# A change to a kernel

A Trainium2 kernel in raw Bass. Each change is traced through the code before it is run; then its result is given, and at the end why.

## The inputs

From the reference program:

~~~python
D_MODEL = 1024
BATCH = 1
SEQ = 1024
DEPTH = 1
DEC_BATCH = 8
DEC_SEQ = 4
PAST_LEN = 256
PAGE_SIZE = 128
N_META = 16
ATT_WIDTH = D_MODEL // 2
POOL_WIDTH = D_MODEL - ATT_WIDTH
N_ATT_HEADS = 4
HEAD_DIM = ATT_WIDTH // N_ATT_HEADS
QK_DIM = HEAD_DIM // 2
ROPE_DIM = QK_DIM // 4
ROPE_THETA = 500000.0
POOL_WINDOWS = (2, 4, 8, 16)
N_POOL_GROUPS = len(POOL_WINDOWS)
POOL_GROUP_DIM = POOL_WIDTH // N_POOL_GROUPS
POOL_STATE = max(POOL_WINDOWS) - 1
IN_WIDTH = 3 * ATT_WIDTH + POOL_WIDTH
N_KEYS = 128
N_EXPERTS = N_KEYS * N_KEYS
PEER_HEADS = 8
PEER_QDIM = 256
PEER_HALF = PEER_QDIM // 2
PEER_TOPK = 16
PEER_BLOCK = 128
Q_BLOCK = 128
EPS = 1e-6
NEG = -1e30
kernel_name = 'hymba_diffattn_pool_peer_step'
_drawn_inputs = setup_inputs
def setup_inputs(seed: int = 0) -> dict:
    key = jax.random.key(seed)
    ks = jax.random.split(key, 26)
    f32 = jnp.float32
    n_pages = PAST_LEN // PAGE_SIZE
    n_pool = (DEC_BATCH * n_pages * 5) // 4
    nrm = lambda k, s, sc: jax.random.normal(k, s, f32) * sc
    gain = lambda k, s: 1.0 + 0.05 * jax.random.normal(k, s, f32)
    perm = jax.random.permutation(ks[5], n_pool)[:DEC_BATCH * n_pages]
    return {
        'x_prompt': nrm(ks[0], (BATCH, SEQ, D_MODEL), 1.0),
        'x_sample': nrm(ks[1], (DEC_BATCH, DEC_SEQ, D_MODEL), 1.0),
        'cache_k': nrm(ks[2], (DEPTH, n_pool, PAGE_SIZE, N_ATT_HEADS, 2 * QK_DIM), 1.0),
        'cache_v': nrm(ks[3], (DEPTH, n_pool, PAGE_SIZE, N_ATT_HEADS, HEAD_DIM), 1.0),
        'state_pool': nrm(ks[4], (DEPTH, DEC_BATCH, POOL_STATE, POOL_WIDTH), 1.0),
        'page_table': perm.reshape(DEC_BATCH, n_pages).astype(jnp.int32),
        'meta_tokens': nrm(ks[6], (N_META, D_MODEL), 1.0),
        'norm1_g': gain(ks[7], (DEPTH, D_MODEL)),
        'w_in': nrm(ks[8], (DEPTH, D_MODEL, IN_WIDTH), D_MODEL ** -0.5),
        'q_norm_g': gain(ks[9], (DEPTH, QK_DIM)),
        'k_norm_g': gain(ks[10], (DEPTH, QK_DIM)),
        'lambda_q1': nrm(ks[11], (DEPTH, QK_DIM), 0.1),
        'lambda_k1': nrm(ks[12], (DEPTH, QK_DIM), 0.1),
        'lambda_q2': nrm(ks[13], (DEPTH, QK_DIM), 0.1),
        'lambda_k2': nrm(ks[14], (DEPTH, QK_DIM), 0.1),
        'subln_g': gain(ks[15], (DEPTH, HEAD_DIM)),
        'w_pool': nrm(ks[16], (DEPTH, N_POOL_GROUPS, POOL_GROUP_DIM, POOL_GROUP_DIM), POOL_GROUP_DIM ** -0.5),
        'b_pool': nrm(ks[17], (DEPTH, N_POOL_GROUPS, POOL_GROUP_DIM), 0.02),
        'pool_scale': gain(ks[18], (DEPTH, POOL_WIDTH)),
        'w_out': nrm(ks[19], (DEPTH, D_MODEL, D_MODEL), D_MODEL ** -0.5),
        'norm2_g': gain(ks[20], (DEPTH, D_MODEL)),
        'w_query': nrm(ks[21], (DEPTH, D_MODEL, PEER_HEADS * PEER_QDIM), D_MODEL ** -0.5),
        'sub_keys': nrm(ks[22], (DEPTH, PEER_HEADS, 2, N_KEYS, PEER_HALF), PEER_HALF ** -0.5),
        'w_u': nrm(ks[23], (DEPTH, N_EXPERTS, D_MODEL), D_MODEL ** -0.5),
        'w_v': nrm(ks[24], (DEPTH, N_EXPERTS, D_MODEL), 0.3),
    }
def setup_inputs(seed=0):
    import zlib
    import numpy as np
    out = dict(_drawn_inputs(seed))
    spreads = {}
    factors = {'b_pool': 3.407}
    for name, (base, spread) in spreads.items():
        noise = np.random.default_rng([zlib.crc32(name.encode()), seed]).standard_normal(out[name].shape)
        drawn = base * np.exp(spread * noise) if base else spread * noise
        out[name] = __import__('jax').numpy.asarray(drawn.astype(out[name].dtype))
    for name, factor in factors.items():
        out[name] = (out[name] * factor).astype(out[name].dtype)
    return out
~~~

## The kernel

This version passes the check below. Parts that the changes do not touch are left out, as marked.

~~~python
import math
from contextlib import ExitStack
import concourse.bass as bass
from concourse import mybir
import numpy as np
F32 = mybir.dt.float32
BF16 = mybir.dt.bfloat16
I32 = mybir.dt.int32
U32 = mybir.dt.uint32
ALU = mybir.AluOpType
ACT = mybir.ActivationFunctionType
AX = mybir.AxisListType
P = 128
D = 1024
DC = D // P
ATT = 512
HEADS = 4
QK = 64
# ... lines 19 to 21 left out
META = 16
SEQ = 1024
SEQS = 8
NEW = 4
PAST = 256
PAGE = 128
PAGES = PAST // PAGE
TILES = 9
LAST = TILES - 1
TAIL = META + SEQ - LAST * P
ROWS8 = TAIL + SEQS * NEW
KEYS = LAST * P
KTW = KEYS + ROWS8
WINDOWS = (2, 4, 8, 16)
STATE = 15
PH = 8
NK = 128
TOPK = 16
GROUPS = 2 * PH
PICKS = PH * TOPK
# ... lines 42 to 44 left out
LAM_INIT = 0.8 - 0.6 * math.exp(-0.3 * 0)
SLOTS = 5
GRP = 4
# ... lines 48 to 83 stand in the diff
    def __call__(self, sem, more=1):
        self.count[sem] = self.count.get(sem, 0) + more
        return self.count[sem]
    def settle(self):
        for sem, n in self.count.items():
            self.eng.sem_inc(sem, -n)
        self.count = {}
def build(nc, x, xT, g1T, w_in, gqk, cs, mt, mst, state, w_pool, b_poolT, scaleT, wqT, skT, g2T, g2b, lams,
          rows01, w_out, subT, mask, mext, msam, ktc, vc, pages, wuv, iota,
          y_all, k_all, v_all, p_last, state_old):
    with ExitStack() as ctx:
        def sb(name, n, dt=F32):
            return ctx.enter_context(nc.sbuf_tensor(name, [P, n], dt))
        def pb(name, n):
# ... lines 98 to 103 stand in the diff
        KT = sb("KT", HEADS * KTW)
        V = sb("V", TILES * ATT)
        work = sb("work", 4096)
        h2c = sb("h2c", D)
        g2w = sb("g2w", D)
        maskw = sb("maskw", 512)
# ... lines 110 to 116 left out
        idx_n = sb("idx_n", PICKS, I32)
        idx_c = sb("idx_c", PICKS, I32)
        gate_n = sb("gate_n", PICKS)
        gate_c = sb("gate_c", PICKS)
        dots = sb("dots", SLOTS)
# ... lines 122 to 125 left out
        pt = sb("pt", SEQS * PAGES, I32)
# ... lines 127 to 129 left out
        ring = [big1[:, 8192 + 2048 * i:8192 + 2048 * (i + 1)] for i in range(4)] + [slot5[:, :]]
        att = maskw
        w_route = big2[:, :].rearrange("p (c n) -> p c n", c=DC)
        KT3 = KT[:, :].rearrange("p (h n) -> p h n", h=HEADS)
# ... lines 134 to 151 left out
        e0, e1, aT, x1n = (work[:, a:a + 1024] for a in (0, 1024, 2048, 3072))
        scores = work[:, 0:2048].rearrange("p (g n) -> p g n", g=GROUPS)
# ... lines 154 to 156 left out
        qT = qpw[:, 0:512].rearrange("p (h n) -> p h n", h=HEADS)
# ... lines 158 to 162 left out
        tpos = qpw[:, 896:1024].bitcast(U32).rearrange("p (h k) -> p h k", h=PH)
# ... lines 164 to 176 stand in the diff
        eps = col(36)
# ... lines 178 to 182 left out
        ss2, rs2, r2 = col(60), col(61), col(62)
        gsum, grec = col(64, 8), col(72, 8)
        snm, ssum, src, scoef = col(80), col(81), col(82), col(83)
# ... lines 186 to 188 left out
        Y = pb("Y", 1024)
        S0 = pb("S0", 1024)
        S1 = pb("S1", 1024)
        T = pb("T", 512)
        O = pb("O", 512)
        S = [S0, S1]
# ... lines 195 to 200 stand in the diff
        c_act = sem("c_act")
# ... lines 202 to 224 left out
        stored = sem("stored")
# ... lines 226 to 241 left out
        x1n_free = sem("x1n_free")
# ... lines 243 to 245 left out
        s_free = sem("s_free")
        s_ready = sem("s_ready")
        nm_ready, exp_ready = sem("nm_ready"), sem("exp_ready")
        a_ready, a_used = sem("a_ready"), sem("a_used")
        t_free, t_ready = sem("t_free"), sem("t_ready")
        t_evac = sem("t_evac")
        o_ready, o_free = sem("o_ready"), sem("o_free")
# ... lines 253 to 256 left out
        x1_ready, x1_sq = sem("x1_ready"), sem("x1_sq")
# ... lines 258 to 266 stand in the diff
        slot_free = [sem(f"slot_free{s}") for s in range(SLOTS)]
        landed = [sem(f"landed{s}") for s in range(SLOTS)]
        dot_ready = sem("dot_ready")
        diag_ready = sem("diag_ready")
        y_ready = sem("y_ready")
        y_free = sem("y_free")
# ... lines 273 to 279 stand in the diff
        @block.sync
        def _(sp):
# ... lines 282 to 336 left out
            def a_load(t):
                sp.wait_ge(a_over, n(a_over))
                sp.dma_start(mask_sb, mask[t]).then_inc(mask_in, 16)
# ... lines 340 to 360 stand in the diff
                sp.dma_start(y_all[t][0:r, :], (aT if r == P else e0)[0:r, :]).then_inc(stored, 16)
# ... lines 362 to 373 stand in the diff
        def _(pool):
# ... lines 375 to 391 left out
            def head(par):
                pool.wait_ge(xT_in[par], n(xT_in[par], 16))
                v = hxT[par].rearrange("p (c n) -> p c n", c=DC)
                pool.tensor_tensor(v, v, hg1.unsqueeze(2).to_broadcast([P, DC, P]), ALU.mult).then_inc(pool_own, 1)
                pool.wait_ge(pool_own, n(pool_own))
                pool.sem_inc(xg_ready, 1)
# ... lines 398 to 401 left out
            head(0)
            pool.sem_inc(head_over, 1)
            n.settle()
            def gather(r, steps):
# ... lines 406 to 417 stand in the diff
            gather(ROWSF, PICKS // 2)
        @block.tensor
        def _(pe):
            n = Counter(pe)
            def head(par, first=False, last=False):
# ... lines 423 to 518 left out
            def values(h, u, last):
                if u == 0:
                    pe.wait_ge(t_evac, n(t_evac, 3 if last else 2))
                    pe.sem_inc(a_used, 1)
                    if h == 0:
# ... lines 524 to 571 stand in the diff
                pe.wait_ge(t_free, n(t_free))
                for h in range(HEADS):
                    mm = pe.transpose(T[:, h * P:(h + 1) * P], att[:, h * P:(h + 1) * P], ident[:, :])
                mm.then_inc(t_ready, 1)
            def project(u):
                c, m = divmod(u, 2)
                if u == 0:
                    pe.wait_ge(t_evac, n(t_evac))
                    pe.wait_ge(s_free, n(s_free))
                lhs = aT[:, c * P:(c + 1) * P] if c < HEADS else pyT[:, c - HEADS, :]
                mm = pe.matmul(S0[:, m * 512:(m + 1) * 512], lhs, w_out_sb[:, c, m * 512:(m + 1) * 512],
                               start=(c == 0), stop=(c == DC - 1), skip_group_check=True)
                if u == 2 * DC - 1:
                    mm.then_inc(proj_ready, 1)
# ... lines 586 to 593 left out
            def route(u):
                q, c = divmod(u, DC)
                if u == 0:
                    pe.wait_ge(t_evac, n(t_evac, 2))
                    pe.wait_ge(s_free, n(s_free))
                mm = pe.matmul(route_bank[q], aT[:, c * P:(c + 1) * P], w_route[:, c, q * 512:(q + 1) * 512],
# ... lines 600 to 607 stand in the diff
                    for m in at.head(k, at.flip, h):
# ... lines 609 to 615 stand in the diff
                            if k == s + 2 * i + 1:
                                sample_scores(GRP * g + i)
                            if k == s + 12 + 2 * i + 1:
                                sample_values(GRP * g + i)
                        if k == s + 10:
# ... lines 621 to 633 stand in the diff
                    pe.wait_ge(h2_ready, n(h2_ready))
                    for m in range(2):
                        mm = pe.matmul(Y[:, m * 512:(m + 1) * 512], ident[:, :], x1n[:, m * 512:(m + 1) * 512],
# ... lines 637 to 643 stand in the diff
                                   ring[s][0:r, D + m * 512:D + (m + 1) * 512],
# ... lines 645 to 660 stand in the diff
        def _(act):
# ... lines 662 to 668 left out
            def head(par, t):
                act.wait_ge(x_in[par], n(x_in[par], 16))
                act.activation(hx[par], hx[par], ACT.Square, accum_out=ss1).then_inc(act_own, 1)
                act.wait_ge(act_own, n(act_own))
                act.activation(rs1, ss1, ACT.Sqrt, scale=1.0 / D, bias=eps).then_inc(sq_ready, 1)
                act.wait_ge(r1_ready, n(r1_ready))
                act.wait_ge(qk_free, n(qk_free))
                for q in range(4):
                    act.wait_ge(z_ready, n(z_ready))
                    dst = [hqk[par][:, 0:512], hqk[par][:, 512:1024], V3[:, t, :], hp[par]][q]
                    act.activation(dst, zbank[q], ACT.Copy, scale=rs1).then_inc(act_own, 1)
                    act.wait_ge(act_own, n(act_own))
                    act.sem_inc(z_free, 1)
                    if q == 1:
                        act.sem_inc(qk_raw, 1)
                    if q == 2:
                        act.wait_ge(ss16_ready, n(ss16_ready))
                        act.activation(rs16, ss16, ACT.Sqrt, scale=1.0 / QK, bias=eps).then_inc(rs16_ready, 1)
                act.sem_inc(p_ready, 1)
                act.sem_inc(v_store, 1)
                act.wait_ge(qTp_ready, n(qTp_ready))
                act.activation(hqp[par][:, 0:512], qTp, ACT.Copy).then_inc(act_own, 1)
                act.wait_ge(act_own, n(act_own))
                act.sem_inc(qTp_free, 1)
                act.sem_inc(qp_store, 1)
                act.wait_ge(dTp_ready, n(dTp_ready))
                act.activation(hdT, dTp, ACT.Copy).then_inc(dT_ready, 1)
# ... lines 696 to 706 left out
            def exps(c, last):
# ... lines 708 to 710 left out
                if last:
                    act.activation([ex0, ex1][c], [ex0, ex1][c], ACT.Exp, scale=-1.0, bias=nm[:, c:c + 1],
                                   accum_out=sums[:, 2 + c:3 + c]).then_inc(act_own, 1)
                act.wait_ge(act_own, n(act_own, 2 if last else 1))
                if c == 1:
                    act.sem_inc(exp_ready, 1)
            def evac(dst, src):
                act.wait_ge(t_ready, n(t_ready))
                act.activation(dst, src, ACT.Copy).then_inc(act_own, 1)
# ... lines 720 to 727 stand in the diff
                    for m in at.head(k, at.flip, h):
                        if h == 0 and m == 0:
                            act.wait_ge(y_stored, n(y_stored))
# ... lines 731 to 742 stand in the diff
                                           ACT.Copy).then_inc(act_own, 1)
                            act.activation(PT[0:ROWS8, 2, :], T[0:ROWS8, 2 * P:3 * P], ACT.Copy).then_inc(act_own, 1)
                            act.wait_ge(act_own, n(act_own, 2))
# ... lines 746 to 766 left out
                for q in range(4):
                    if k == at.take[q]:
# ... lines 769 to 773 left out
                        act.wait_ge(act_own, n(act_own))
                        act.sem_inc(sc_ready, 1)
                        if q == 3:
                            act.sem_inc(s_free, 1)
                if k == at.gate + 1:
# ... lines 779 to 786 stand in the diff
                act.activation(amp[0:r, s:s + 1], gel[0:r, s:s + 1], ACT.Copy, scale=gate_c[0:r, k:k + 1])\
                    .then_inc(act_own, 1)
                act.wait_ge(act_own, n(act_own))
# ... lines 790 to 805 stand in the diff
        def _(dve):
# ... lines 807 to 812 left out
            dve.sem_inc(kTp_free, 1)
# ... lines 814 to 822 stand in the diff
            dve.wait_ge(c_dve, n(c_dve, 9 * 16))
            for i in range(2):
                dve.tensor_tensor_reduce(out=att[:, i * 128:i * 128 + QK], in0=att[:, i * 128:i * 128 + QK],
                                         in1=att[:, i * 128 + QK:(i + 1) * 128], scale=1.0, scalar=0.0,
                                         op0=ALU.mult, op1=ALU.add, accum_out=lamt[:, i:i + 1]).then_inc(dve_own, 1)
# ... lines 828 to 929 left out
            def combine(part, last):
# ... lines 931 to 943 left out
                else:
                    dve.scalar_tensor_tensor(e0, e0, rc[:, 0:1], e1, ALU.mult, ALU.add).then_inc(dve_own, 1)
                    if last:
                        dve.scalar_tensor_tensor(ex0, ex0, rc[:, 0:1], ex1, ALU.mult, ALU.add).then_inc(dve_own, 1)
                    dve.wait_ge(dve_own, n(dve_own, 2 if last else 1))
                    dve.sem_inc(a_ready, 1)
            def sample(k, g, s):
# ... lines 951 to 998 stand in the diff
                        if i == 0:
# ... lines 1000 to 1020 stand in the diff
                    dve.max(values[:, g, lo:lo + 8], source[:, g, :]).then_inc(dve_own, 1)
                dve.wait_ge(dve_own, n(dve_own, m))
                for g in which:
                    dve.max_index(indices[:, g, lo:lo + 8], values[:, g, lo:lo + 8], source[:, g, :])\
# ... lines 1025 to 1046 left out
            def top_part(q, u):
# ... lines 1048 to 1075 left out
                if u == 9:
                    lookup(pick2, posb, 1, q)
                    dve.scalar_tensor_tensor(pick1[:, ks], pick1[:, ks], float(NK), pick2[:, ks], ALU.mult, ALU.add)\
                        .then_inc(dve_own, 1)
# ... lines 1080 to 1099 stand in the diff
                        .then_inc(ss4_ready, 1)
                if k == at.norm:
# ... lines 1102 to 1115 left out
                if k == at.r2:
                    dve.wait_ge(rs2_ready, n(rs2_ready))
# ... lines 1118 to 1125 stand in the diff
                        .then_inc(dve_own, 1)
                    dve.wait_ge(dve_own, n(dve_own))
                    dve.sem_inc(gexp_in, 1)
                if k == at.gate + 2:
# ... lines 1130 to 1134 left out
                    dve.tensor_tensor(g3, g3, grec.unsqueeze(2).to_broadcast([P, PH, TOPK]), ALU.mult)\
# ... lines 1136 to 1165 stand in the diff
                dve.tensor_copy((aT if r == P else e0)[0:r, :], Y[0:r, :]).then_inc(dve_own, 1)
# ... lines 1167 to 1200 stand in the diff
    pos[META + SEQ:LAST * P + ROWS8] = PAST + np.arange(SEQS * NEW) % NEW
# ... lines 1202 to 1260 left out
    mask, mext, msam = masks(ml_dtypes.bfloat16)
# ... lines 1262 to 1282 left out
        ktc=a["cache_k"][0].transpose(0, 3, 2, 1).reshape(n_pool, P, HEADS * PAGE),
        vc=a["cache_v"][0].reshape(n_pool, PAGE, HEADS * P),
        pages=a["page_table"].reshape(1, -1),
        wuv=np.concatenate([a["w_u"][0], a["w_v"][0]], 1),
# ... lines 1287 to 1295 left out
    for name, shape in outs.items():
# ... lines 1297 to 1307 left out
~~~

## The check

Each version is built for the chip and then run in the instruction-level simulator with its race detector on. The run must end, and the outputs must be finite and agree with the reference within bounds. A version can fail by a data race, a semaphore race, a deadlock, NaN or inf, wrong values, a read of memory that it has not written, or a refusal by the build. The simulator fills memory that was never written with NaN and refuses most reads of bytes that still belong to an earlier tile. The race detector takes semaphore waits and drains, with what follows from them, as order. Queue order serves between TensorE's matmuls and transposes, except in the row-tile case below; on another engine it does not order a compute instruction's write after an earlier compute instruction's read, whatever the distance. It also counts as data races, when nothing orders them, two engines on one PSUM bank and 32-partition quadrant, reads included; two matmuls from different row tiles of one tiling mode into one bank and quadrant; and two Pool instructions in which different Q7 cores both read or both write the same 16 partitions, the cores being counted from each operand's start partition. A wait on an engine's compute instruction covers its earlier compute instructions. Most reads of SBUF or PSUM bytes last written under another tensor's name are refused, padding included.

## Change 1, to the kernel above

~~~diff
--- before.py
+++ after.py
@@ -48,36 +48,32 @@
 SW = PAST + ROWS8
 FOLD = 64
 ROWSF = FOLD + ROWS8
+TOPU = 10
+_SHORT = -PICKS % SLOTS
+_LONG = (PICKS - _SHORT * (SLOTS - 1)) // SLOTS
+SLOT = [s for i in range(_LONG + _SHORT) for s in range(SLOTS - 1 if 10 <= i < 10 + _SHORT else SLOTS)]
+USE = [SLOT[:k + 1].count(SLOT[k]) for k in range(PICKS)]
+EARLY = 2
 class Plan:
-    def __init__(self, last):
-        self.head0, self.headw = 1, 6 if last else 9
-        self.scores = (0, 0, 1, 1) if last else (0, 1, 2, 3)
-        self.scale = (2, 2) if last else (3, 4)
-        self.exp = (2, 2) if last else (3, 5)
-        self.combine = (3, 3) if last else (6, 7)
-        self.flip = (4, 5) if last else (8, 9)
-        self.values = (6, 6, 6, 6) if last else (10, 11, 12, 13)
-        self.sample0, self.samplew = 27, 20
-        self.att = 67 if last else 42
-        self.squares, self.norm, self.flip_att = self.att + 1, self.att + 3, self.att + 4
-        self.pace = 4 if last else 1
-        self.project = self.flip_att + 1
-        self.x1 = self.project + 2 * DC // self.pace
-        self.flip_x1 = (self.x1 + 1, self.x1 + 2)
-        self.r2 = self.x1 + 2
-        self.route = self.x1 + 3
-        self.take = [self.route + (q + 1) * DC // self.pace for q in range(4)]
-        self.top = self.take[0] + 1
-        self.top_pace = 2 if last else 1
-        self.gate = self.top + 4 * TOPU // self.top_pace
-    def head(self, k, at, h):
-        return [i for i, a in enumerate(at) if k == self.head0 + self.headw * h + a]
-    @staticmethod
-    def run(k, start, total, pace):
-        return range(max(0, (k - start) * pace), max(0, min(total, (k - start + 1) * pace)))
-TOPU = 10
-PROMOTE = PICKS - 10
-PLANS = {last: Plan(last) for last in (False, True)}
+    head0, headw = 1, 9
+    scores, scale, exp = (0, 1, 2, 3), (3, 4), (3, 5)
+    combine, flip, values = (6, 7), (8, 9), (10, 11, 12, 13)
+    sample0, samplew = 1, 20
+    sample_out = sample0 + samplew * SEQS // GRP
+    att = head0 + HEADS * headw + 5
+    squares, norm, flip_att = att + 1, att + 3, att + 4
+    project = flip_att + 1
+    x1 = project + 2 * DC
+    flip_x1 = (x1 + 1, x1 + 2)
+    r2 = x1 + 2
+    route = x1 + 3
+    take = (route + DC, route + 2 * DC, route + 3 * DC, route + 4 * DC)
+    top = take[0] + 1
+    gate = top + 4 * TOPU
+    promote = PICKS - 10
+    @classmethod
+    def head(cls, k, at, h):
+        return [i for i, a in enumerate(at) if k == cls.head0 + cls.headw * h + a]
 class Counter:
     def __init__(self, eng):
         self.eng, self.count = eng, {}
@@ -98,6 +94,7 @@
             return ctx.enter_context(nc.psum_tensor(name, [P, n], F32))
         def sem(name):
             return ctx.enter_context(nc.semaphore(name))
+        sam_dram = nc.dram_tensor("sam_dram", [P, ATT], F32).ap()
         qp_dram = nc.dram_tensor("qp_dram", [TILES, P, 1024], F32).ap()
         big1 = sb("big1", 16384)
         big2 = sb("big2", 16384)
@@ -164,13 +161,16 @@
         mask_sb = maskw[:, :].bitcast(BF16)
         posa, posb, pick1, pick2 = (maskw[:, a:a + PICKS] for a in (0, 128, 256, 384))
         ex0, ex1, exT = ext[:, 0:ROWS8], ext[:, ROWS8:2 * ROWS8], ext[:, 2 * ROWS8:]
-        Kb = work[:, 0:1024].rearrange("p (g h n) -> p g h n", g=PAGES, h=HEADS)
-        Vb = work[:, 0:1024].rearrange("p (g n) -> p g n", g=PAGES)
-        Ps = work[:, 1024:1024 + SW]
-        PT = work[:, 1536:1536 + 3 * P].rearrange("p (k n) -> p k n", k=3)
-        QZ = work[:, 2048:2048 + P * (1 + HEADS)]
-        AZ = work[:, 2048:2048 + P * (1 + 3 * HEADS)]
-        msam_sb = maskw[:, 0:SW]
+        sam = big1[:, 8192:16384]
+        QZ = sam[:, 0:P * (1 + HEADS)]
+        AZ = sam[:, 640:640 + P * (1 + 3 * HEADS)]
+        Ps = sam[:, 2304:2304 + SW]
+        PT = sam[:, 2608:2608 + 3 * P].rearrange("p (k n) -> p k n", k=3)
+        msam_sb = [sam[:, 3008 + SW * g:3008 + SW * (g + 1)] for g in range(SEQS // GRP)]
+        sam_q = sam[:, 3648:4160].rearrange("p (h n) -> p h n", h=HEADS)
+        sam_o = sam[:, 4160:4160 + ATT]
+        sam_kv = [sam[:, a:a + PAGES * 512] for a in (4672, 5696)]
+        add_o = e1[:, ATT:2 * ATT]
         def col(i, n=1):
             return sm[:, i:i + n]
         ss1, rs1, ss16, rs16 = col(0), col(1), col(4, 16), col(20, 16)
@@ -195,6 +195,7 @@
         zbank = [Y[:, 0:512], Y[:, 512:1024], S0[:, 0:512], S0[:, 512:1024]]
         qTp, kTp = S1[:, 0:512], S1[:, 512:1024]
         dTp, pyp = T[:, :], O[:, :]
+        sam_s, sam_y = Y[:, 0:SW], Y[:, 512:1024]
         route_bank = [S0[:, 0:512], S0[:, 512:1024], S1[:, 0:512], S1[:, 512:1024]]
         pe_own, act_own, dve_own, pool_own = sem("pe_own"), sem("act_own"), sem("dve_own"), sem("pool_own")
         c_w_in = [sem(f"c_w_in{c}") for c in range(DC)]
@@ -258,9 +259,12 @@
         rs2_ready, r2_ready = sem("rs2_ready"), sem("r2_ready")
         route_ready, sc_ready = sem("route_ready"), sem("sc_ready")
         gexp_in, gexp_out = sem("gexp_in"), sem("gexp_out")
-        e_free = sem("e_free")
-        kv_in = sem("kv_in")
-        msam_in, msam_free = sem("msam_in"), sem("msam_free")
+        kv_free = sem("kv_free")
+        kv_in = [sem("kv_in0"), sem("kv_in1")]
+        sam_in = sem("sam_in")
+        sam_min, sam_exp, sam_a = sem("sam_min"), sem("sam_exp"), sem("sam_a")
+        sam_store, sam_stored = sem("sam_store"), sem("sam_stored")
+        add_free, add_in = sem("add_free"), sem("add_in")
         qz_ready, qz_free = sem("qz_ready"), sem("qz_free")
         pt_ready = sem("pt_ready")
         idx_lo, idx_hi = sem("idx_lo"), sem("idx_hi")
@@ -273,7 +277,7 @@
         y_store = sem("y_store")
         y_stored = sem("y_stored")
         x1n_read = sem("x1n_read")
-        h2_ready = sem("h2_ready")
+        h2_ready, gate_ready = sem("h2_ready"), sem("gate_ready")
         block = ctx.enter_context(nc.Block())
         def tile_rows(t):
             return P if not isinstance(t, int) or t < LAST else ROWS8
@@ -340,21 +344,23 @@
                 sp.dma_start(qpw[:, :], qp_dram[t]).then_inc(qp_in, 16)
                 if isinstance(t, int) and t == LAST:
                     sp.dma_start(emask[:, :], mext).then_inc(mask_in, 16)
-                    sample_load()
                 sp.wait_ge(x1n_free, n(x1n_free))
                 sp.dma_start(x1n, x[t]).then_inc(x1_in, 16)
             def sample_load():
                 for g in range(SEQS // GRP):
-                    sp.wait_ge(msam_free, n(msam_free))
-                    sp.dma_start(msam_sb, msam[g]).then_inc(msam_in, 16)
-                    for what in (ktc, vc):
-                        for b in range(GRP * g, GRP * g + GRP):
-                            sp.wait_ge(e_free, n(e_free))
-                            for i in range(PAGES):
-                                page = sp.value_load(pt[0:1, b * PAGES + i:b * PAGES + i + 1],
-                                                     min_val=0, max_val=ktc.shape[0] - 1)
-                                dst = Kb[:, i, :, :].rearrange("p h n -> p (h n)") if what is ktc else Vb[:, i, :]
-                                sp.dma_start(dst, what[page]).then_inc(kv_in, 16)
+                    sp.dma_start(msam_sb[g], msam[g]).then_inc(sam_in, 16)
+                sp.dma_start(sam_q.rearrange("p h n -> p (h n)"), qp_dram[LAST][:, 0:512]).then_inc(sam_in, 16)
+                for i in range(2 * SEQS):
+                    g, what, b = i // (2 * GRP), (ktc, vc)[i // GRP % 2], i % GRP
+                    sp.wait_ge(kv_free, n(kv_free))
+                    for j in range(PAGES):
+                        at = (GRP * g + b) * PAGES + j
+                        page = sp.value_load(pt[0:1, at:at + 1], min_val=0, max_val=ktc.shape[0] - 1)
+                        sp.dma_start(sam_kv[i % 2][:, j * 512:(j + 1) * 512], what[page]).then_inc(kv_in[i % 2], 16)
+                sp.wait_ge(sam_store, n(sam_store))
+                sp.dma_start(sam_dram, sam_o).then_inc(stored, 16)
+                sp.wait_ge(stored, n(stored, 16))
+                sp.sem_inc(sam_stored, 1)
             def y_out(t):
                 r = tile_rows(t)
                 sp.wait_ge(y_store, n(y_store))
@@ -362,12 +368,15 @@
                 sp.wait_ge(stored, n(stored, 16))
                 sp.sem_inc(y_stored, 1)
             a_load(0)
+            sample_load()
             n.settle()
             with sp.Fori(0, LAST - 1) as t:
                 a_load(t + 1)
                 y_out(t)
                 n.settle()
             a_load(LAST)
+            sp.wait_ge(add_free, n(add_free))
+            sp.dma_start(add_o, sam_dram).then_inc(add_in, 16)
             y_out(LAST - 1)
             y_out(LAST)
         @block.gpsimd
@@ -406,12 +415,12 @@
                 for k in range(steps):
                     if k == 0:
                         pool.wait_ge(idx_lo, n(idx_lo))
-                    if k == PICKS // 2 or steps < PICKS and k == 0:
+                    if k == PICKS // 2:
                         pool.wait_ge(idx_hi, n(idx_hi))
-                    pool.wait_ge(slot_free[k % SLOTS], n(slot_free[k % SLOTS]))
-                    pool.indirect_dma_start(ring[k % SLOTS][0:r, :], None, wuv,
+                    pool.wait_ge(slot_free[SLOT[k]], n(slot_free[SLOT[k]]))
+                    pool.indirect_dma_start(ring[SLOT[k]][0:r, :], None, wuv,
                                             bass.IndirectOffsetOnAxis(ap=idx_c[0:r, k:k + 1], axis=0)
-                                            ).then_inc(landed[k % SLOTS], 16)
+                                            ).then_inc(landed[SLOT[k]], 16)
                 n.settle()
             with pool.Fori(0, LAST):
                 gather(P, PICKS)
@@ -524,48 +533,45 @@
                         pe.wait_ge(o_free, n(o_free))
                 for b in (2 * u, 2 * u + 1):
                     mm = pe.matmul(O[:, h * P:(h + 1) * P], aT[:, b * P:(b + 1) * P], V3[:, b, h * P:(h + 1) * P],
-                                   start=(b == 0 and (h == 0 or not last)), stop=(b == LAST - 1) and not last,
-                                   skip_group_check=True)
+                                   start=(b == 0), stop=(b == LAST - 1) and not last, skip_group_check=True)
                 if u == 3 and last:
                     mm = pe.matmul(O[:, h * P:(h + 1) * P], exT[0:ROWS8, :], V3[0:ROWS8, LAST, h * P:(h + 1) * P],
-                                   start=False, stop=False, skip_group_check=True)
-                    if h == HEADS - 1:
-                        mm.then_inc(qz_free, 1)
-                elif u == 3 and h == HEADS - 1:
+                                   start=False, stop=True, skip_group_check=True)
+                if u == 3 and h == HEADS - 1:
                     mm.then_inc(o_ready, 1)
             def sample_scores(b):
                 bl = b % GRP
-                if bl == 0:
-                    pe.wait_ge(s_free, n(s_free))
                 pe.wait_ge(qz_ready, n(qz_ready))
-                pe.wait_ge(kv_in, n(kv_in, 32))
+                pe.wait_ge(kv_in[b % 2], n(kv_in[b % 2], 32))
                 for h in range(HEADS):
                     lo = P + P * h - (bl * 32 + h * 8)
                     w = QZ[:, lo:lo + P]
                     a, z = (bl == 0 and h == 0), (bl == GRP - 1 and h == HEADS - 1)
                     for i in range(PAGES):
-                        pe.matmul(S0[:, i * P:(i + 1) * P], w, Kb[:, i, h, :], start=a and i == 0, stop=z, skip_group_check=True)
-                    mm = pe.matmul(S1[:, 0:ROWS8], w, KT3[:, h, KEYS:KTW], start=a, stop=z, skip_group_check=True)
+                        pe.matmul(sam_s[:, i * P:(i + 1) * P], w, sam_kv[b % 2][:, (i * HEADS + h) * P:(i * HEADS + h + 1) * P],
+                                  start=a and i == 0, stop=z, skip_group_check=True)
+                    mm = pe.matmul(sam_s[:, PAST:SW], w, KT3[:, h, KEYS:KTW], start=False, stop=z,
+                                   skip_group_check=True)
                 mm.then_inc(qz_free, 1)
             def sample_flip():
-                pe.wait_ge(a_ready, n(a_ready))
+                pe.wait_ge(sam_a, n(sam_a))
                 pe.wait_ge(t_free, n(t_free))
                 pe.transpose(T[:, 0:P], Ps[:, 0:P], ident[:, :])
                 pe.transpose(T[:, P:2 * P], Ps[:, P:2 * P], ident[:, :])
                 pe.transpose(T[0:ROWS8, 2 * P:3 * P], Ps[:, 2 * P:SW], ident[:, :]).then_inc(t_ready, 1)
             def sample_values(b):
                 pe.wait_ge(qz_ready, n(qz_ready))
-                pe.wait_ge(kv_in, n(kv_in, 32))
+                pe.wait_ge(kv_in[b % 2], n(kv_in[b % 2], 32))
                 for h in range(HEADS):
                     z = b == SEQS - 1
-                    for i in range(3):
+                    for i in range(PAGES + 1):
                         lo = P + P * (HEADS * i + h) - (TAIL + NEW * b)
                         if i < PAGES:
-                            w, v = AZ[:, lo:lo + P], Vb[:, i, h * P:(h + 1) * P]
+                            w, v = AZ[:, lo:lo + P], sam_kv[b % 2][:, i * 512 + h * P:i * 512 + (h + 1) * P]
                         else:
                             w, v = AZ[0:ROWS8, lo:lo + P], V3[0:ROWS8, LAST, h * P:(h + 1) * P]
-                        mm = pe.matmul(O[:, h * P:(h + 1) * P], w, v, start=False, stop=z and i == 2,
-                                       skip_group_check=True)
+                        mm = pe.matmul(sam_y[:, h * P:(h + 1) * P], w, v, start=(b == 0 and h == 0 and i == 0),
+                                       stop=z and i == PAGES, skip_group_check=True)
                 mm.then_inc(qz_free, 1)
             def flip_att():
                 pe.wait_ge(att_ready, n(att_ready))
@@ -600,8 +606,8 @@
                                start=(c == 0), stop=(c == DC - 1), skip_group_check=True)
                 if c == DC - 1:
                     mm.then_inc(route_ready, 1)
-            def a_part(k, last):
-                at = PLANS[last]
+            def a_part(k, last=False, samples=False):
+                at = Plan
                 for h in range(HEADS):
                     for u in at.head(k, at.scores, h):
                         scores_of(h, u, last)
@@ -609,7 +615,7 @@
                         flip(m, last)
                     for u in at.head(k, at.values, h):
                         values(h, u, last)
-                if last:
+                if samples:
                     for g in range(SEQS // GRP):
                         s = at.sample0 + at.samplew * g
                         for i in range(GRP):
@@ -621,13 +627,13 @@
                             sample_flip()
                 if k == at.flip_att:
                     flip_att()
-                for u in at.run(k, at.project, 2 * DC, at.pace):
-                    project(u)
+                if at.project <= k < at.project + 2 * DC:
+                    project(k - at.project)
                 for m in range(2):
                     if k == at.flip_x1[m]:
                         flip_x1(m)
-                for u in at.run(k, at.route, 4 * DC, at.pace):
-                    route(u)
+                if at.route <= k < at.route + 4 * DC:
+                    route(k - at.route)
             def g_step(k, r, steps):
                 if k == 0:
                     pe.wait_ge(y_free, n(y_free))
@@ -637,7 +643,7 @@
                                        start=True, stop=False, skip_group_check=True)
                     mm.then_inc(x1n_read, 1)
                 pe.wait_ge(diag_ready, n(diag_ready))
-                s = k % SLOTS
+                s = SLOT[k]
                 w = P if r == P else ROWS8
                 for m in range(2):
                     mm = pe.matmul(Y[0:w, m * 512:(m + 1) * 512], diag[0:r, s * P:s * P + w],
@@ -645,16 +651,16 @@
                                    start=False, stop=(k == steps - 1), skip_group_check=True)
                 mm.then_inc(slot_free[s] if k < steps - 1 else y_ready, 1)
             for k in range(PICKS):
-                a_part(k, False)
+                a_part(k, samples=True)
             n.settle()
             with pe.Fori(0, LAST - 1):
                 for k in range(PICKS):
                     g_step(k, P, PICKS)
-                    a_part(k, False)
+                    a_part(k)
                 n.settle()
             for k in range(PICKS):
                 g_step(k, P, PICKS)
-                a_part(k, True)
+                a_part(k, last=True)
             for k in range(PICKS // 2):
                 g_step(k, ROWSF, PICKS // 2)
         @block.scalar
@@ -720,8 +726,8 @@
                 act.wait_ge(act_own, n(act_own))
                 act.sem_inc(t_free, 1)
                 act.sem_inc(t_evac, 1)
-            def a_part(k, last):
-                at = PLANS[last]
+            def a_part(k, last=False, samples=False):
+                at = Plan
                 for h in range(HEADS):
                     for c in at.head(k, at.exp, h):
                         exps(c, last)
@@ -731,12 +737,12 @@
                         evac(aT[:, m * 512:(m + 1) * 512], T[:, :])
                         if last and m == 1:
                             evac(exT[0:ROWS8, :], T[0:ROWS8, 0:P])
-                if last:
+                if samples:
                     for g in range(SEQS // GRP):
                         s = at.sample0 + at.samplew * g
                         if k == s + 9:
-                            act.wait_ge(nm_ready, n(nm_ready))
-                            act.activation(Ps, Ps, ACT.Exp, scale=-1.0, bias=snm, accum_out=ssum).then_inc(exp_ready, 1)
+                            act.wait_ge(sam_min, n(sam_min))
+                            act.activation(Ps, Ps, ACT.Exp, scale=-1.0, bias=snm, accum_out=ssum).then_inc(sam_exp, 1)
                         if k == s + 10:
                             act.wait_ge(t_ready, n(t_ready))
                             act.activation(PT[:, 0:2, :], T[:, 0:2 * P].rearrange("p (k n) -> p k n", k=2),
@@ -779,8 +785,16 @@
                     act.wait_ge(gexp_in, n(gexp_in))
                     act.activation(gate_n[:, :], gate_n[:, :], ACT.Exp).then_inc(gexp_out, 1)
             def g_step(k, r):
-                s = k % SLOTS
+                s = SLOT[k]
                 w = P if r == P else ROWS8
+                if k == 0:
+                    act.wait_ge(gate_ready, n(gate_ready))
+                    act.activation(gate_c[:, :], gate_n[:, :], ACT.Copy).then_inc(act_own, 1)
+                    act.wait_ge(act_own, n(act_own))
+                    if r < P:
+                        act.activation(gate_c[FOLD:ROWSF, 0:PICKS // 2], gate_n[0:ROWS8, PICKS // 2:], ACT.Copy)\
+                            .then_inc(act_own, 1)
+                        act.wait_ge(act_own, n(act_own))
                 act.wait_ge(dot_ready, n(dot_ready))
                 act.activation(gel[0:r, s:s + 1], dots[0:r, s:s + 1], ACT.Gelu).then_inc(act_own, 1)
                 act.wait_ge(act_own, n(act_own))
@@ -790,16 +804,16 @@
                 act.activation(diag[0:r, s * P:s * P + w], (ident if r == P else fold_id)[0:r, 0:w], ACT.Copy,
                                scale=amp[0:r, s:s + 1]).then_inc(diag_ready, 1)
             for k in range(PICKS):
-                a_part(k, False)
+                a_part(k, samples=True)
             n.settle()
             with act.Fori(0, LAST - 1):
                 for k in range(PICKS):
                     g_step(k, P)
-                    a_part(k, False)
+                    a_part(k)
                 n.settle()
             for k in range(PICKS):
                 g_step(k, P)
-                a_part(k, True)
+                a_part(k, last=True)
             for k in range(PICKS // 2):
                 g_step(k, ROWSF)
         @block.vector
@@ -814,9 +828,7 @@
             dve.sem_inc(py_free, 1)
             dve.sem_inc(fold_free, 2)
             dve.sem_inc(s_free, 1)
-            dve.sem_inc(y_free, 1)
-            for s in range(SLOTS):
-                dve.sem_inc(slot_free[s], 1)
+            dve.sem_inc(kv_free, 2)
             dve.sem_inc(y_stored, 2)
             dve.sem_inc(x1n_free, 1)
             dve.sem_inc(a_over, 1)
@@ -951,48 +963,34 @@
                 for i in range(GRP):
                     b = GRP * g + i
                     if k == s + 2 * i:
-                        if i == 0:
-                            if g == 0:
-                                dve.wait_ge(a_used, n(a_used))
-                                dve.wait_ge(qz_free, n(qz_free))
+                        if b == 0:
+                            dve.wait_ge(sam_in, n(sam_in, 16 * (SEQS // GRP + 1)))
                             dve.memset(QZ, 0.0).then_inc(dve_own, 1)
-                            dve.wait_ge(dve_own, n(dve_own))
-                            dve.sem_inc(msam_free, 1)
-                            dve.sem_inc(e_free, 1)
+                            dve.memset(AZ, 0.0).then_inc(dve_own, 1)
+                            dve.wait_ge(dve_own, n(dve_own, 2))
                         if i > 0:
                             dve.wait_ge(qz_free, n(qz_free))
-                            dve.sem_inc(e_free, 1)
+                            dve.sem_inc(kv_free, 1)
                         for c in range(2):
                             r = slice(QK * c, QK * c + QK)
                             dve.tensor_copy(QZ[r, P:].rearrange("p (h n) -> p h n", h=HEADS)[:, :, c * NEW:(c + 1) * NEW],
-                                            qT[r, :, TAIL + NEW * b:TAIL + NEW * (b + 1)]).then_inc(dve_own, 1)
+                                            sam_q[r, :, TAIL + NEW * b:TAIL + NEW * (b + 1)]).then_inc(dve_own, 1)
                         dve.wait_ge(dve_own, n(dve_own, 2))
                         dve.sem_inc(qz_ready, 1)
                 if k == s + 8:
                     dve.wait_ge(qz_free, n(qz_free))
-                    dve.wait_ge(msam_in, n(msam_in, 16))
-                    dve.tensor_tensor(Ps[:, 0:PAST], S0[:, 0:PAST], msam_sb[:, 0:PAST], ALU.add).then_inc(dve_own, 1)
-                    dve.wait_ge(dve_own, n(dve_own))
-                    dve.tensor_tensor(Ps[:, PAST:SW], S1[:, 0:ROWS8], msam_sb[:, PAST:SW], ALU.add)\
-                        .then_inc(dve_own, 1)
-                    dve.wait_ge(dve_own, n(dve_own))
-                    dve.sem_inc(s_free, 1)
-                    dve.tensor_scalar(Ps, Ps, -(QK ** -0.5), None, ALU.mult).then_inc(dve_own, 1)
-                    dve.wait_ge(dve_own, n(dve_own))
-                    dve.tensor_reduce(snm, Ps, AX.X, ALU.min).then_inc(dve_own, 1)
-                    dve.wait_ge(dve_own, n(dve_own))
-                    dve.sem_inc(nm_ready, 1)
+                    dve.sem_inc(kv_free, 1)
+                    dve.tensor_tensor_reduce(out=Ps, in0=sam_s, in1=msam_sb[g], scale=-(QK ** -0.5), scalar=3e38,
+                                             op0=ALU.add, op1=ALU.min, accum_out=snm).then_inc(dve_own, 1)
+                    dve.wait_ge(dve_own, n(dve_own))
+                    dve.sem_inc(sam_min, 1)
                 if k == s + 10:
-                    dve.wait_ge(exp_ready, n(exp_ready))
+                    dve.wait_ge(sam_exp, n(sam_exp))
                     dve.reciprocal(src, ssum).then_inc(dve_own, 1)
                     dve.wait_ge(dve_own, n(dve_own))
                     dve.tensor_tensor(src, src, scoef, ALU.mult).then_inc(dve_own, 1)
                     dve.wait_ge(dve_own, n(dve_own))
-                    dve.tensor_scalar(Ps, Ps, src, None, ALU.mult).then_inc(dve_own, 1)
-                    dve.wait_ge(dve_own, n(dve_own))
-                    dve.sem_inc(a_ready, 1)
-                    dve.memset(AZ, 0.0).then_inc(dve_own, 1)
-                    dve.wait_ge(dve_own, n(dve_own))
+                    dve.tensor_scalar(Ps, Ps, src, None, ALU.mult).then_inc(sam_a, 1)
                 for i in range(GRP):
                     b = GRP * g + i
                     if k == s + 12 + 2 * i:
@@ -1000,21 +998,27 @@
                             dve.wait_ge(pt_ready, n(pt_ready))
                         else:
                             dve.wait_ge(qz_free, n(qz_free))
-                        dve.sem_inc(e_free, 1)
-                        for kind in range(3):
+                            dve.sem_inc(kv_free, 1)
+                        for kind in range(PAGES + 1):
                             r = slice(0, P if kind < PAGES else ROWS8)
                             src4 = PT[r, kind, i * 32:(i + 1) * 32].rearrange("p (h n) -> p h n", h=HEADS)
                             to = AZ[r, P + P * HEADS * kind:P + P * HEADS * (kind + 1)]\
                                 .rearrange("p (h n) -> p h n", h=HEADS)[:, :, 0:NEW]
                             dve.tensor_tensor(to, src4[:, :, 0:NEW], src4[:, :, NEW:2 * NEW], ALU.add)\
                                 .then_inc(dve_own, 1)
-                        dve.wait_ge(dve_own, n(dve_own, 3))
+                        dve.wait_ge(dve_own, n(dve_own, PAGES + 1))
                         dve.sem_inc(qz_ready, 1)
                 if k == s + 19:
                     dve.wait_ge(qz_free, n(qz_free))
-                    if g == SEQS // GRP - 1:
-                        dve.sem_inc(o_ready, 1)
-                        dve.sem_inc(x1n_free, 1)
+                    dve.sem_inc(kv_free, 1)
+            def sample_out():
+                dve.tensor_copy(sam_o, sam_y).then_inc(dve_own, 1)
+                dve.wait_ge(dve_own, n(dve_own))
+                dve.sem_inc(sam_store, 1)
+                dve.sem_inc(y_free, 1)
+                dve.wait_ge(sam_stored, n(sam_stored))
+                for s in range(SLOTS):
+                    dve.sem_inc(slot_free[s], 1)
             def top16(values, indices, source, which, lo):
                 m = len(which)
                 for g in which:
@@ -1080,20 +1084,27 @@
                     dve.wait_ge(dve_own, n(dve_own))
                     dve.tensor_copy(idx_n[:, ks], pick1[:, ks]).then_inc(dve_own, 1)
                     dve.wait_ge(dve_own, n(dve_own))
-            def a_part(k, last):
-                at = PLANS[last]
+            def a_part(k, last=False, samples=False):
+                at = Plan
                 for h in range(HEADS):
                     for c in at.head(k, at.scale, h):
                         scale_mask(h, c, last)
                     for part in at.head(k, at.combine, h):
                         combine(part, last)
-                if last:
+                        if last and h == HEADS - 1 and part == 1:
+                            dve.sem_inc(add_free, 1)
+                if samples:
                     for g in range(SEQS // GRP):
                         sample(k, g, at.sample0 + at.samplew * g)
+                    if k == at.sample_out:
+                        sample_out()
                 if k == at.squares:
-                    if not last:
-                        dve.wait_ge(a_used, n(a_used))
+                    dve.wait_ge(a_used, n(a_used))
                     dve.wait_ge(att_raw, n(att_raw))
+                    if last:
+                        dve.wait_ge(add_in, n(add_in, 16))
+                        dve.tensor_tensor(att[:, :], att[:, :], add_o, ALU.add).then_inc(dve_own, 1)
+                        dve.wait_ge(dve_own, n(dve_own))
                     dve.tensor_tensor(e1[:, 0:ATT], att[:, :], att[:, :], ALU.mult).then_inc(dve_own, 1)
                     dve.wait_ge(dve_own, n(dve_own))
                     dve.tensor_reduce(ss4, e1[:, 0:ATT].rearrange("p (h n) -> p h n", h=HEADS), AX.X, ALU.add)\
@@ -1118,8 +1129,8 @@
                     dve.reciprocal(r2, rs2).then_inc(dve_own, 1)
                     dve.wait_ge(dve_own, n(dve_own))
                     dve.sem_inc(r2_ready, 1)
-                for u in at.run(k, at.top, 4 * TOPU, at.top_pace):
-                    top_part(*divmod(u, TOPU))
+                if at.top <= k < at.top + 4 * TOPU:
+                    top_part(*divmod(k - at.top, TOPU))
                 g3 = gate_n[:, :].rearrange("p (h k) -> p h k", h=PH)
                 if k == at.gate:
                     dve.tensor_tensor(g3, tv, tv[:, :, 0:1].to_broadcast([P, PH, TOPK]), ALU.subtract)\
@@ -1136,30 +1147,38 @@
                         .then_inc(dve_own, 1)
                     dve.wait_ge(dve_own, n(dve_own))
                     dve.sem_inc(a_over, 1)
-            def promote_lo():
-                dve.tensor_copy(idx_c[:, 0:PICKS // 2], idx_n[:, 0:PICKS // 2]).then_inc(dve_own, 1)
-                dve.wait_ge(dve_own, n(dve_own))
+            def promote_lo(last=False):
+                half = slice(0, PICKS // 2)
+                dve.tensor_copy(idx_c[:, half], idx_n[:, half]).then_inc(dve_own, 1)
+                dve.wait_ge(dve_own, n(dve_own))
+                if last:
+                    dve.tensor_copy(idx_c[FOLD:ROWSF, half], idx_n[0:ROWS8, PICKS // 2:]).then_inc(dve_own, 1)
+                    dve.wait_ge(dve_own, n(dve_own))
                 dve.sem_inc(idx_lo, 1)
-            def promote(last):
-                dve.tensor_copy(idx_c[:, PICKS // 2:], idx_n[:, PICKS // 2:]).then_inc(dve_own, 1)
-                dve.tensor_copy(gate_c[:, :], gate_n[:, :]).then_inc(dve_own, 1)
+            def promote(last=False):
+                if not last:
+                    dve.tensor_copy(idx_c[:, PICKS // 2:], idx_n[:, PICKS // 2:]).then_inc(dve_own, 1)
+                    dve.wait_ge(dve_own, n(dve_own))
+                    dve.sem_inc(idx_hi, 1)
                 dve.scalar_tensor_tensor(h2c[:, :], x1n, r2, g2w[:, :], ALU.mult, ALU.mult).then_inc(dve_own, 1)
-                dve.wait_ge(dve_own, n(dve_own, 3))
+                dve.wait_ge(dve_own, n(dve_own))
                 if last:
-                    half = slice(0, PICKS // 2), slice(PICKS // 2, PICKS)
-                    dve.tensor_copy(idx_c[FOLD:ROWSF, half[0]], idx_n[0:ROWS8, half[1]]).then_inc(dve_own, 1)
-                    dve.tensor_copy(gate_c[FOLD:ROWSF, half[0]], gate_n[0:ROWS8, half[1]]).then_inc(dve_own, 1)
                     dve.tensor_copy(h2c[FOLD:ROWSF, :], h2c[0:ROWS8, :]).then_inc(dve_own, 1)
-                    dve.wait_ge(dve_own, n(dve_own, 3))
-                dve.sem_inc(idx_hi, 1)
+                    dve.wait_ge(dve_own, n(dve_own))
+                dve.sem_inc(gate_ready, 1)
                 dve.sem_inc(h2_ready, 1)
             def g_step(t, k, r):
-                s = k % SLOTS
-                of_tile = len(range(s, PICKS, SLOTS))
-                dve.wait_ge(landed[s], t * (16 * of_tile) + 16 * (k // SLOTS + 1))
-                dve.tensor_tensor_reduce(out=ring[s][0:r, 0:D], in0=ring[s][0:r, 0:D], in1=h2c[0:r, :], scale=1.0,
-                                         scalar=0.0, op0=ALU.mult, op1=ALU.add,
-                                         accum_out=dots[0:r, s:s + 1]).then_inc(dot_ready, 1)
+                s = SLOT[k]
+                dve.wait_ge(landed[s], t * (16 * SLOT.count(s)) + 16 * USE[k])
+                dot = dve.tensor_tensor_reduce(out=ring[s][0:r, 0:D], in0=ring[s][0:r, 0:D], in1=h2c[0:r, :],
+                                               scale=1.0, scalar=0.0, op0=ALU.mult, op1=ALU.add,
+                                               accum_out=dots[0:r, s:s + 1])
+                if k < PICKS - 1:
+                    dot.then_inc(dot_ready, 1)
+                else:
+                    dot.then_inc(dve_own, 1)
+                    dve.wait_ge(dve_own, n(dve_own))
+                    dve.sem_inc(dot_ready, 1)
             def finish(r, last_slot):
                 dve.wait_ge(y_ready, n(y_ready))
                 dve.sem_inc(slot_free[last_slot], 1)
@@ -1167,34 +1186,36 @@
                 dve.wait_ge(dve_own, n(dve_own))
                 dve.sem_inc(y_free, 1)
                 dve.sem_inc(y_store, 1)
-            for k in range(PICKS):
-                a_part(k, False)
-            promote_lo()
-            n.settle()
-            with dve.Fori(0, LAST - 1) as t:
-                promote(False)
-                for k in range(PICKS):
+            def g_rest(t, last):
+                for k in range(EARLY, PICKS):
                     g_step(t, k, P)
-                    if k == 1:
+                    if k == EARLY:
                         dve.wait_ge(x1n_read, n(x1n_read))
                         dve.sem_inc(x1n_free, 1)
-                    a_part(k, False)
-                    if k == PROMOTE:
-                        promote_lo()
-                finish(P, (PICKS - 1) % SLOTS)
+                    a_part(k, last)
+                    if k == Plan.promote:
+                        promote_lo(last)
+            def turn(t, last):
+                promote(last)
+                for k in range(EARLY):
+                    g_step(t, k, ROWSF if last else P)
+                finish(P, SLOT[PICKS - 1])
+            for k in range(PICKS):
+                a_part(k, samples=True)
+            promote_lo()
+            promote()
+            for k in range(EARLY):
+                g_step(0, k, P)
+            n.settle()
+            with dve.Fori(0, LAST - 1) as t:
+                g_rest(t, False)
+                turn(t + 1, False)
                 n.settle()
-            promote(False)
-            for k in range(PICKS):
-                g_step(LAST - 1, k, P)
-                if k == 1:
-                    dve.wait_ge(x1n_read, n(x1n_read))
-                a_part(k, True)
-            finish(P, (PICKS - 1) % SLOTS)
-            promote_lo()
-            promote(True)
-            for k in range(PICKS // 2):
+            g_rest(LAST - 1, True)
+            turn(LAST, True)
+            for k in range(EARLY, PICKS // 2):
                 g_step(LAST, k, ROWSF)
-            finish(ROWS8, 0)
+            finish(ROWS8, SLOT[PICKS // 2 - 1])
 def rotary_table():
     pos = np.zeros(TILES * P)
     pos[:META + SEQ] = np.arange(META + SEQ)
~~~

### Trace

1. Inventory, in diff order.
   - Plan becomes one schedule. SLOT, USE and EARLY are new.
   - sam_dram is added. Sample buffers move to `big1[:, 8192:16384]`, and add_o is the upper half of e1.
   - sam_s and sam_y sit in Y's two banks.
   - New semaphores: kv_free, kv_in[2], sam_*, add_*, gate_ready.
   - SP: sample_load runs after a_load(0), and an add_o load follows a_load(LAST).
   - Pool indexes by SLOT, and the last gather drops idx_hi.
   - PE: start/stop flags of values; samples write Y.
   - ACT: samples move to tile 0, and gate_c is copied by ACT.
   - DVE: sample, sample_out, add_o, promote, two early dots per tile, finish later.

2. Slot table. `_SHORT` = -128 % 5 = 2 and `_LONG` = (128-8)//5 = 24. Rounds 0..9 give 50 picks, rounds 10 and 11 give four each (58), and 14 rounds of five give 128. SLOT[127]=4 and SLOT[63]=0. Counts are 26 for slots 0..3 and 24 for slot 4. The landed wait `t*16*count+16*USE[k]` matches: tile 1, k=0 needs 416+16 on slot 0, and its earlier 26 uses gave 416.

3. Can early dots deadlock? DVE in turn waits landed[0] and landed[1] before finish. Pool needs slot_free[0] and slot_free[1], raised by PE at k=123 and k=124, neither of which needs finish. idx_lo came at k=118. Slot 4 (k=127) is released by finish and next used at k=4, dotted after finish. No cycle. With the old modulo table tile ends would not line up; this one does.

4. Is h2c overwritten while the last dot reads it? At k=127 the dot increments dve_own and DVE waits before raising dot_ready, so promote starts after all reads. The fold copy follows a wait. diag and dots columns 0 and 1 are reused only after landed, hence after PE's matmuls at 123 and 124. Ordered.

5. gate_c: ACT waits gate_ready, copies, waits act_own, then folds rows 0..47 into 64..111 with another wait. Its earlier gate_c reads were waited through act_own. The next DVE write of gate_n is at k=115, after sc_ready from ACT's later work. Promote raises gate_ready 1+7+1=9 times, and ACT waits 9. h2_ready is likewise 9.

6. idx_c: promote_lo writes the low half at 118, after picks 0..63 landed. The high half is written in turn after pick 127 landed. In the last case the fold precedes idx_lo, so the dropped idx_hi wait has no data left to guard. idx_hi: 8 increments, 8 waits.

7. Plan numbers: att 42, squares 43, flip_att 46, project 47, x1 63, r2 65, route 66, take 74..98, top 75, gate 115, promote 118. top ends at 114. DVE's g_rest omits a_part at k=0 and 1; the first printed DVE head work is scale at k=4, and samples run only in the full pre-loop. Nothing printed is lost.

8. Sample layout. SW=304. QZ 0..640, AZ 640..2304, Ps 2304..2608, PT 2608..2992, masks 3008..3616, sam_q 3648..4160, sam_o to 4672, kv to 5696 and 6720. Disjoint and below 8192.

9. Load handshake. kv_free starts at 2. Sixteen loads alternate buffers, and b%2 equals i%2 since GRP is 4. Load 2 needs the first release, which DVE gives after qz_free for unit 0. Each semaphore receives two DMAs of 16 and is reused only after release, so 32 means both landed. Releases are 4+4 per group. qz_free is 8 waits against 8 increments per group.

10. Are single memsets of QZ and AZ enough? Every unit rewrites the same columns (c*NEW of each block; 0:NEW of each block), and only the window lo moves. Smallest AZ lo is 128-44=84 and the largest end is 1664-16. Values stay correct. The group 1 rewrite at k=21 follows the qz_free wait at k=20.

11. PSUM. In Y bank 0 one start at bl=0, h=0, page 0 clears the bank; page 1 and the 48 own columns have start False and overwrite on clear bits, as the Trainium skill's PSUM page states. Bank 1 has one start at b=0, then accumulates over eight sequences. DVE reads bank 0 after qz_free, and PE writes it again only after qz_ready. sample_out at k=41 follows the qz_free wait at 40 and then frees Y. In O each head now starts separately, but head h is complete before h+1 clears bits, and a clear leaves data. Fine.

12. T order in tile 0: flips at 9,10,18,19,27,28,36,37; sample flips at 11 and 31, the same on PE and ACT. DVE k=9 gives sam_min, ACT k=10 gives sam_exp, DVE k=11 gives sam_a, PE k=11 transposes. No cycle. The T release after the PT copy is in left-out lines the change keeps.

13. `tensor_tensor_reduce` with scale -(1/8), ADD, MIN and seed 3e38 replaces add, scale, min. If scale multiplies the sum, it equals the old three steps. The skill does not say which operand scale applies to; the name and its placement support the sum. One PSUM input and one SBUF input are legal. A small doubt remains.

14. Ring reuse: slot_free is first raised after sam_stored, when PE, ACT, DVE and both SP directions on sam are done. y_free is first raised in sample_out.

15. add_o. DVE raises add_free after combine part 1 of head 3 (k=35), having waited on its e1 reads. SP loads from sam_dram, whose store it waited for, and DVE waits 16 at k=43. Squares write only e1[:, 0:512]. SP has already passed y_out(6), which tile 8's aT needs, so blocking on add_free holds nothing. Rows outside 16..47 of sam_y are zero sums, all written.

16. x1n_free: initial 1 plus eight g_rest releases serve nine loads, each after x1n_read. a_used at squares in the last tile replaces the wait removed from sample. s_free loses paired waits and increments.

17. Start of sample_load: it overwrites the upper big1, reads qp_dram[LAST] and pt. The head's end waits are left out. SP presumably reuses big regions for later weights after the same point, but this cannot be confirmed.

18. Weighing: no certain fault found. The riskiest new access is the early write of h2c with dots of the next tile before finish, closed by `dot.then_inc(dve_own, 1)` and its wait. Residual risk is the unseen head-to-sample ordering, which would show as a data race. The forecast is a pass.

Verdict before the run: it passes the check (chance of passing: 77 in 100).

### Result

The version passed the check.

## Why change 1 passed

A near version failed with a data race:

~~~text
RaceCondition: Single-core race (core 0)
WRITE(h2c) without proper synchronization with prior op READ(h2c) which is DVE instruction #4316, but this WRITE is only synchronized with DVE instructions through #4307.
Prior Instruction I-8797 : DVE TENSOR_TENSOR_REDUCE wait:S[landed4]>=3072 out=[dt.float32@slot5_set:[[2048, 128], [1, 1024]], dt.float32@dots_set+4:[[5, 128], [1, 1]]] in=[dt.float32@slot5_set:[[2048, 128], [1, 1024]], dt.float32@h2c_set:[[1024, 128], [1, 1024]], 0, 1] isa_opcode=174 verify=True op_name=TENSOR_TENSOR_REDUCE rd1_en=True subdim=0 shape=CustomDveShape.TTSS imm2=0.0 row=1 perf_max=0 stateful=False 
[cut]
~~~

From that version to this one:

~~~diff
--- before.py
+++ after.py
@@ -1171,7 +1171,13 @@
                 s = SLOT[k]
                 dve.wait_ge(landed[s], t * (16 * SLOT.count(s)) + 16 * USE[k])
-                dve.tensor_tensor_reduce(out=ring[s][0:r, 0:D], in0=ring[s][0:r, 0:D], in1=h2c[0:r, :], scale=1.0,
-                                         scalar=0.0, op0=ALU.mult, op1=ALU.add,
-                                         accum_out=dots[0:r, s:s + 1]).then_inc(dot_ready, 1)
+                dot = dve.tensor_tensor_reduce(out=ring[s][0:r, 0:D], in0=ring[s][0:r, 0:D], in1=h2c[0:r, :],
+                                               scale=1.0, scalar=0.0, op0=ALU.mult, op1=ALU.add,
+                                               accum_out=dots[0:r, s:s + 1])
+                if k < PICKS - 1:
+                    dot.then_inc(dot_ready, 1)
+                else:
+                    dot.then_inc(dve_own, 1)
+                    dve.wait_ge(dve_own, n(dve_own))
+                    dve.sem_inc(dot_ready, 1)
             def finish(r, last_slot):
                 dve.wait_ge(y_ready, n(y_ready))
~~~

The easiest place to break was the write of `h2c`. In the kernel before the change, `finish` came before `promote`. Its `y_ready` wait followed the last matmul, which followed `diag_ready`, which followed ACT's use of the last dot, so `h2c` was free. Now `turn` calls `promote` first, and `finish` comes after two dots of the next tile. That chain no longer stands in front of the write.

What keeps it right is the `k == PICKS - 1` branch: `dot.then_inc(dve_own, 1)`, the wait on `dve_own`, and only then `dve.sem_inc(dot_ready, 1)`. DVE thus knows its own last read of `h2c` has ended, and this wait covers the earlier dots too. The branch is needed in `turn(LAST, True)`: in the turns before it, `promote` copies the high half of `idx_c` and waits on `dve_own` before it writes `h2c`, and that wait covers the dots already. With `last` set, the copy and its wait are skipped.

The near version lacks just this branch. Its message names a write of `h2c` against a read by a `TENSOR_TENSOR_REDUCE` waiting for `landed4` at 3072. With 24 uses of slot 4 per tile, 7 * 384 + 384 = 3072, which is pick 127 of tile 7. The unprinted writer is likely the `scalar_tensor_tensor` in `turn(LAST, True)`. The message says DVE was covered only through #4307, not #4316.

The deciding rule is the check's own: off TensorE, queue order does not order a compute instruction's write after an earlier compute instruction's read.

On a chip. No chip run of this version is shown, and a pass in the simulator leaves that open.

The trace in hindsight. The forecast was right. Step 4 decided it and step 18 named the same access and line; the near version's race confirms both.

Step 3 has one aside that reads as more than it is: "With the old modulo table tile ends would not line up". It is true that 127 % 5 is 2, so a tile would not end on slot 4, but no deadlock follows from that: slots 0 and 1 are released by PE at picks 125 and 126, so the next tile's two early picks could still proceed, with shorter reuse distance (not run).

The other recounted numbers hold, among them 9 `gate_ready`, 8 `idx_hi`, 16 loads against 18 `kv_free`, and nine `x1n` loads.

Step 13 guessed that `scale` multiplies the sum; the pass supports this in the simulator. Steps 12 and 17 leaned on left-out lines; the simulator found no race there.

To carry over. When a buffer refill on VectorE is moved ahead of a wait that came back through other engines, check that VectorE still waits for its own last read of that buffer before the write.
